# A change to a kernel

A Trainium2 kernel in raw Bass. Each change is traced through the code before it is run; then its result is given, and at the end why.

## The inputs

From the reference program:

~~~python
D_MODEL = 2048
BATCH = 1
SEQ = 256
DEPTH = 1
DEC_BATCH = 8
DEC_SEQ = 4
PAST_LEN = 2048
PAGE_SIZE = 128
N_HEADS = 16
N_KV_HEADS = 4
HEAD_DIM = 64
Q_GROUP = N_HEADS // N_KV_HEADS
ATTN_WIDTH = N_HEADS * HEAD_DIM
KV_WIDTH = N_KV_HEADS * HEAD_DIM
WINDOW = 128
ATTN_BLOCK = 128
ROPE_THETA = 10000.0
POOL_WINDOWS = (2, 4, 8, 16)
N_POOL_GROUPS = 4
POOL_WIDTH = D_MODEL // 2
POOL_GROUP = POOL_WIDTH // N_POOL_GROUPS
POOL_OUT_GROUP = D_MODEL // N_POOL_GROUPS
POOL_HIST = max(POOL_WINDOWS) - 1
IN_WIDTH = ATTN_WIDTH + 2 * KV_WIDTH + POOL_WIDTH + 2 * D_MODEL
PEER_HEADS = 8
N_KEYS = 128
N_EXPERTS = N_KEYS * N_KEYS
D_KEY = 256
HALF_KEY = D_KEY // 2
PEER_TOPK = 16
PEER_CHUNK = 128
ALPHA = (2.0 * DEPTH) ** 0.25
BETA = (8.0 * DEPTH) ** -0.25
LN_EPS = 1e-5
NEG_INF = -1e30
kernel_name = 'hybrid_pool_swa_peer_decode_step'
_drawn_inputs = setup_inputs
def setup_inputs(seed: int = 0) -> dict:
    key = jax.random.key(seed)
    ks = jax.random.split(key, 24)
    f32 = jnp.float32
    buf = min(WINDOW, PAST_LEN)
    nrm = lambda k, shape, scale: jax.random.normal(k, shape, f32) * scale
    return {
        'x_prompt': nrm(ks[0], (BATCH, SEQ, D_MODEL), 1.0),
        'x_sample': nrm(ks[1], (DEC_BATCH, DEC_SEQ, D_MODEL), 1.0),
        'cache_k': nrm(ks[2], (DEC_BATCH, buf, N_KV_HEADS, HEAD_DIM), 1.0),
        'cache_v': nrm(ks[3], (DEC_BATCH, buf, N_KV_HEADS, HEAD_DIM), 1.0),
        'state_pool': nrm(ks[4], (DEC_BATCH, POOL_HIST, POOL_WIDTH), 1.0),
        'w_in': nrm(ks[5], (D_MODEL, IN_WIDTH), D_MODEL ** -0.5),
        'b_in': nrm(ks[6], (IN_WIDTH,), 0.02),
        'attn_sinks': nrm(ks[7], (N_HEADS,), 0.5),
        'w_attn_br': nrm(ks[8], (ATTN_WIDTH, D_MODEL), ATTN_WIDTH ** -0.5),
        'w_pool': nrm(ks[9], (N_POOL_GROUPS, POOL_GROUP, POOL_OUT_GROUP), POOL_GROUP ** -0.5),
        'pool_scale': 1.0 + nrm(ks[10], (N_POOL_GROUPS, POOL_OUT_GROUP), 0.1),
        'w_out': nrm(ks[11], (D_MODEL, D_MODEL), BETA * D_MODEL ** -0.5),
        'ln1_g': 1.0 + nrm(ks[12], (D_MODEL,), 0.02),
        'ln1_b': nrm(ks[13], (D_MODEL,), 0.02),
        'w_query': nrm(ks[14], (D_MODEL, PEER_HEADS * D_KEY), D_MODEL ** -0.5),
        'sub_keys': nrm(ks[15], (PEER_HEADS, 2, N_KEYS, HALF_KEY), HALF_KEY ** -0.5),
        'peer_u': nrm(ks[16], (N_EXPERTS, D_MODEL), D_MODEL ** -0.5),
        'peer_v': nrm(ks[17], (N_EXPERTS, D_MODEL), BETA),
        'ln2_g': 1.0 + nrm(ks[18], (D_MODEL,), 0.02),
        'ln2_b': nrm(ks[19], (D_MODEL,), 0.02),
    }
def setup_inputs(seed=0):
    import zlib
    import numpy as np
    out = dict(_drawn_inputs(seed))
    spreads = {}
    factors = {'b_in': 2.763, 'attn_sinks': 8.0, 'ln2_g': 2.841, 'ln2_b': 2.912}
    for name, (base, spread) in spreads.items():
        noise = np.random.default_rng([zlib.crc32(name.encode()), seed]).standard_normal(out[name].shape)
        drawn = base * np.exp(spread * noise) if base else spread * noise
        out[name] = __import__('jax').numpy.asarray(drawn.astype(out[name].dtype))
    for name, factor in factors.items():
        out[name] = (out[name] * factor).astype(out[name].dtype)
    return out
~~~

## The kernel

This version passes the check below. Parts that the changes do not touch are left out, as marked.

~~~python
from contextlib import ExitStack
import numpy as np
import concourse.bass as bass
from concourse import mybir
F32 = mybir.dt.float32
F32R = mybir.dt.float32r
U32 = mybir.dt.uint32
ALU = mybir.AluOpType
ACT = mybir.ActivationFunctionType
AX_X = mybir.AxisListType.X
P = 128
D = 2048
# ... lines 13 to 15 left out
T = SEQ + NS
# ... lines 17 to 25 left out
ALPHA = 2.0 ** 0.25
EPS = 1e-5
NEG = -1e30
SCALE = HD ** -0.5
KT = D // P
HU = KT * P // 2
CH = 3
NHALF = 2 * PH
PHASES = {"u": (8, 1), "kv": (4, 1), "q": (8, 1), "gates": (32, 1), "pool": (2, 8), "attn": (8, 2),
          "out": (16, 1), "query": (16, 1), "peer_u": (128, 1), "peer_v": (128, 2)}
UNIT0, OUT0 = {}, {}
_u = _o = 0
for _name, (_n, _k) in PHASES.items():
    UNIT0[_name], OUT0[_name] = _u, _o
    _u += _n
    _o += _n * _k
UNITS = _u
ACT_EV0 = {"u": 0, "kv": 8, "q": 12, "gates": 20, "query": 52, "peer_u": 68}
# ... lines 44 to 51 stand in the diff
TG = TOKS * 8
ROT = (0, 1, 3, 4)
KEY_BANK = (2, 5)
TW = T + 8
CONST = {}
_c = 0
for _name, _n in (("ident", 128), ("cos", T), ("sin", T), ("mask", 2 * WIN), ("smask", WIN + NS),
                  ("ratio", PG * 16), ("iota", 128)):
    CONST[_name] = (_c, _c + _n)
    _c += _n
CONSTS = _c
VEC = {}
_c = 0
for _name, _n in (("b_in", 52), ("scale", 16), ("sink", 16), ("ssink", 4), ("g1", 16), ("b1", 16),
                  ("g2", 16), ("b2", 16)):
    VEC[_name] = (_c, _c + _n)
    _c += _n
VECS = _c
def const_table():
# ... lines 71 to 73 left out
    put("ident", np.eye(P))
# ... lines 75 to 105 left out
def layer(nc, xT, w_in, w_pool, w_attn, w_out, w_query, keysT, peer_u, peer_v, vecs, consts,
# ... lines 107 to 109 left out
    with ctx:
        def sb(name, shape, dt=F32):
            return ctx.enter_context(nc.sbuf_tensor(name, shape, dt))
        def sem(name):
            return ctx.enter_context(nc.semaphore(name))
# ... lines 115 to 124 left out
        ones = sb("ones", [P, P])
# ... lines 126 to 148 left out
        GG, o_front = carve(0, 32, T)
# ... lines 150 to 157 left out
        SIN = GG[:, 20:24, :].rearrange("p a t -> p (a t)").rearrange("p (a n) -> p a n", a=8)
        UOUT = GG[:, 30, 0:8 * NS]
        HOUT = GG[:, 31, 0:8 * HIST]
# ... lines 161 to 179 left out
        SQ = GG[:, 26:28, :]
        SUMF, SQF, FIRST, VAR, RS0, MEAN = (GG[:, n, :] for n in (22, 23, 24, 25, 28, 31))
# ... lines 182 to 190 left out
        LV, o = carve(o, CH, TOPK)
        LI, o = carve(o, CH, TOPK)
        X1, o = carve(o, CH, PH, TOPK)
        X2, o = carve(o, CH, PH, TOPK)
        GA, o = carve(o, CH, PH, TOPK)
        I1, o = carve(o, CH, PH, TOPK)
        I2, o = carve(o, CH, PH, TOPK)
        CS1, o = carve(o, CH, PH, 1)
        AB, o_ab = carve(o_st, 2, 8, T)
        GB, o_ab = carve(o_ab, 2, WITH, 8 * TG)
        assert o_ab == head
        I1T, o_ab = carve(max(o, o_ab + 6 * TOKS * P), T)
        I2T, o_ab = carve(o_ab, T)
        GS, o_ab = carve(o_ab, TOKS, P)
        ps = ctx.enter_context(nc.psum_tensor("ps", [P, 8, 512], F32))
        SB4 = ps[:, 2:6, :]
        TB = ps[:, 6, :]
        OB = ps[:, 7, :]
# ... lines 209 to 214 stand in the diff
            return cst[:, CONST[name][0]:CONST[name][1]]
        def V(name):
            return vec[:, VEC[name][0]:VEC[name][1]]
        loaded = [sem(f"half_loaded_{n}") for n in range(4)]
        hi_ready, lo_ready = sem("hi_ready"), sem("lo_ready")
        outs_done = sem("outs_done")
        ev_act, ev_dve = sem("evicted_by_act"), sem("evicted_by_dve")
        x_loaded = [sem(f"x_loaded_{n}") for n in range(4)]
        vec_in = sem("vec_in")
        x_hi, x_lo = sem("x_hi_ready"), sem("x_lo_ready")
        consts_in, caches_in, state_in, keys_in, x_again = (
            sem(n) for n in ("consts_in", "caches_in", "state_in", "keys_in", "x_again"))
        d_split, k_rope, q_rope = sem("pooled_split"), sem("k_rotated"), sem("q_rotated")
        q_side = sem("sample_q_side_by_side")
        dve = sem("dve_order")
        v_turned, v_copied = sem("v_turned"), sem("v_copied")
        sc_cache, sc_copied, sc_turned = sem("s_cache_scores"), sem("s_scores_copied"), sem("s_scores_turned")
        s_sm, s_exp, s_prob = sem("s_shifted"), sem("s_exp"), sem("s_probs")
# ... lines 233 to 238 left out
        ln_pe, ln_dve, n_aff, n_hi, n_lo = (sem(n) for n in (
            "ln_pe", "ln_dve", "ln_scaled", "h_hi", "h_lo"))
        n_full, y_affine = sem("h_ready"), sem("y_affine_by_dve")
        ln_mean, ln_pcentred = sem("ln_mean"), sem("ln_centred_by_pool")
        ln_centred, ln_var, ln_sqrt, y_normed = (sem(n) for n in (
            "ln_centred", "ln_variance", "ln_sqrt", "y_normed"))
# ... lines 245 to 255 left out
        ones_set = sem("ones_set")
        u_rows, state_set = sem("u_rows_gathered"), sem("pool_state_set")
        block = ctx.enter_context(nc.Block())
        def bc(ap, axis, n):
            a = ap.unsqueeze(axis)
            shape = list(a.shape)
            shape[axis] = n
            return a.broadcast_to(shape)
# ... lines 264 to 275 left out
        def gate_bank(j, t):
            return ps[:, 2 + 2 * (j % 2) + t // 2, 256 * (t % 2):256 * (t % 2) + 256].rearrange(
# ... lines 278 to 285 left out
        def norm_first(ve, own, link, n, done, take):
            def centre(e):
                ve.wait_ge(ev_dve, done + e + 1)
                ve.scalar_tensor_tensor(out=R[:, e, :], in0=TB[:, 0:T], scalar=-float(KT // 2), in1=R[:, e, :],
                                        op0=ALU.mult, op1=ALU.add).then_inc(shifted, 1)
            def add_sum(e):
# ... lines 292 to 296 left out
                if e < KT - 1:
                    marks["sum"] = own.inc(ve.tensor_tensor(SUM, SUM, R[:, e, :], ALU.add))
                else:
                    ve.tensor_tensor(SUMF, SUM, R[:, e, :], ALU.add).then_inc(ln_dve, 1)
            def add_square(e):
# ... lines 302 to 306 left out
                if e < KT - 1:
                    ve.tensor_tensor(SUMSQ, SUMSQ, SQ[:, e % 2], ALU.add).then_inc(sq_added, 1)
                else:
                    ve.tensor_tensor(SQF, SUMSQ, SQ[:, e % 2], ALU.add).then_inc(ln_dve, 1)
            def low(e):
                if n == 0:
                    ve.wait_ge(gr_hi, e + 1)
                    ve.scalar_tensor_tensor(out=bl[:, e, 0:T], in0=R[:, e, :], scalar=V("g1")[:, e:e + 1],
                                            in1=bh[:, e, 0:T].bitcast(F32), op0=ALU.mult, op1=ALU.subtract)\
                        .then_inc(gr_lo, 1)
            def finish(e):
                add_sum(e)
                add_square(e)
            marks = {}
            for e in range(2):
                take(e)
            ve.wait_ge(ev_dve, done + 2)
            ve.tensor_tensor(FIRST, R[:, 0, :], R[:, 1, :], ALU.add).then_inc(ln_dve, 1)
            for e in range(2, 4):
                take(e)
            ve.wait_ge(ln_pe, 3 * n + 1)
# ... lines 328 to 340 stand in the diff
            act.wait_ge(shifted, KT * n + e + 1)
            if e >= 2:
                act.wait_ge(sq_added, (KT - 1) * n + e - 1)
# ... lines 344 to 372 stand in the diff
                else:
                    ve.wait_ge(ln_centred, own_tiles.index(e) + 1)
                ve.tensor_tensor(R[:, e, :], R[:, e, :], RSTD, ALU.mult).then_inc(n_aff, 1)
                if e - 2 >= AFFINE:
                    affine(e - 2)
            for e in range(KT - 2, KT):
                affine(e)
        def norm_pool(pool):
            pool.wait_ge(ln_mean, 2)
# ... lines 382 to 389 stand in the diff
            pe.matmul(TB[:, 0:T], ones[:, :], FIRST, start=True, stop=True).then_inc(ln_pe, 1)
        def norm_sums(pe, n):
# ... lines 392 to 397 stand in the diff
                out = HO[c][r, P * (g // 2):P * (g // 2) + P]
                for kb, pr in enumerate(probs):
                    last = pe.matmul(out, VN[:, kb, g * HD:g * HD + HD], pr[:, g, :],
                                     start=(kb == 0), stop=(kb == len(probs) - 1))
            return last
        @block.sync
        def _(sp):
            def load(src, u0, i, j):
                for h in range(2):
                    sp.wait_ge(lo_ready, 2 * (u0 + j) + h - 3 + i * 4)
                    sp.dma_start(raw[:, j % 2, h * HU:h * HU + HU], src[:, h * HU:h * HU + HU])\
                        .then_inc(loaded[2 * (j % 2) + h], 16)
            def stream(src, u0, n, first=0):
                with sp.Fori(0, n // 2) as i:
                    for j in range(2):
                        load(src[first + 2 * i + j], u0, i, j)
            for n in range(4):
                sp.dma_start(R[:, 4 * n:4 * n + 4, :], xT[:, 4 * n:4 * n + 4, :]).then_inc(x_loaded[n], 16)
# ... lines 416 to 456 left out
            for e in range(0, KT, 2):
                if e < AFFINE:
                    sp.wait_ge(y_normed, e + 2)
                else:
                    sp.wait_ge(y_affine, e + 2 - AFFINE)
# ... lines 462 to 464 left out
        def _(pool):
            def lower_half(j, h, mark):
                pool.wait_ge(hi_ready, mark)
                s = slice(h * HU, h * HU + HU)
                pool.tensor_tensor(wl[:, j, s], raw[:, j, s], wh[:, j, s].bitcast(F32),
                                   ALU.subtract).then_inc(lo_ready, 1)
# ... lines 471 to 473 left out
            for n, (h, j) in enumerate(((0, 0), (0, 1), (1, 0), (1, 1))):
# ... lines 475 to 480 left out
        def _(act):
            def hi(phase, i, j):
# ... lines 483 to 485 left out
                for h in range(2):
                    act.wait_ge(loaded[2 * k + h], 16 * (UNIT0[phase] // 2 + (j + 1) // 2 + 1) + i * 8)
                    s = slice(h * HU, h * HU + HU)
                    act.activation(wh[:, k, s], raw[:, k, s], ACT.Copy).then_inc(hi_ready, 1)
# ... lines 490 to 499 left out
            for n in range(4):
                act.wait_ge(x_loaded[n], 16)
                act.activation(ah[:, 4 * n:4 * n + 4, :], R[:, 4 * n:4 * n + 4, :], ACT.Copy).then_inc(x_hi, 1)
                if n in (0, 1):
                    for j in range(2):
                        act.wait_ge(loaded[2 * j + n], 16)
                        s = slice(n * HU, n * HU + HU)
                        act.activation(wh[:, j, s], raw[:, j, s], ACT.Copy).then_inc(hi_ready, 1)
            act.wait_ge(vec_in, 16)
            act.activation(bh[:, :, T:T + 1], V("g1").unsqueeze(2), ACT.Copy).then_inc(gb_hi, 1)
            act.activation(bh[:, :, T + 1:T + 2], V("b1").unsqueeze(2), ACT.Copy).then_inc(gb_hi, 1)
            def ev_u(i, j):
                wait_out("u", i + j)
                bias = V("b_in")[:, bass.ds(i + j, 1)]
                act.activation(UP[:, bass.ds(i + j, 1), 16:16 + SEQ], ps[:, j:j + 1, 0:SEQ], ACT.Identity, bias=bias)
                act.activation(US[:, bass.ds(i + j, 1), :, 16:20].rearrange("p a b s -> p (a b) s"),
                               ps[:, j, SEQ:T].rearrange("p (b s) -> p b s", b=DB),
# ... lines 517 to 522 left out
            act.activation(HOUT.rearrange("p (a s) -> p a s", a=8), UP[:, :, 16 + SEQ - HIST:], ACT.Copy)\
                .then_inc(u_rows, 1)
            act.activation(UOUT.rearrange("p (a s) -> p a s", a=8 * DB),
                           US[:, :, :, 16:20].rearrange("p a b s -> p (a b) s"), ACT.Copy).then_inc(u_rows, 1)
            act.wait_ge(x_lo, 4)
            def ev_kv(i, j):
                wait_out("kv", i + j)
                act.activation(R[:, bass.ds(8 + i + j, 1), :], ps[:, j:j + 1, 0:T], ACT.Identity,
                               bias=V("b_in")[:, bass.ds(8 + i + j, 1)]).then_inc(ev_act, 1)
            def ev_q(i, j):
                wait_out("q", i + j)
                act.activation(R[:, bass.ds(i + j, 1), :], ps[:, j:j + 1, 0:T], ACT.Identity,
                               bias=V("b_in")[:, bass.ds(12 + i + j, 1)]).then_inc(ev_act, 1)
            def ev_gate(i, j):
                wait_out("gates", i + j)
                act.activation(GG[:, bass.ds(i + j, 1), :], ps[:, j % 2:j % 2 + 1, 0:T], ACT.Sigmoid,
# ... lines 539 to 548 left out
            for j in range(SAMPLE_UNITS):
                if j == 0:
                    act.wait_ge(v_turned, 1)
                    act.wait_ge(d_split, PG)
                    act.activation(VN, TB.rearrange("p (a b) -> p a b", a=2), ACT.Copy).then_inc(v_copied, 1)
                    act.activation(VS[0:NS, :], OB[0:NS, 0:KW], ACT.Copy).then_inc(v_copied, 1)
                if j == 3:
                    act.wait_ge(sc_cache, 1)
                    act.activation(CS, ps[:, 2, :].rearrange("p (a b) -> p a b", a=4), ACT.Copy)\
# ... lines 558 to 562 left out
                if j == 6:
                    act.wait_ge(s_pt, 1)
                    act.activation(CS, TB.rearrange("p (a b) -> p a b", a=4), ACT.Copy).then_inc(s_ptc, 1)
                    act.activation(SM[0:NS, 0:2, :].rearrange("p a b -> p (a b)"),
                                   ps[0:NS, 2, :], ACT.Copy).then_inc(s_ptc, 1)
                hi("gates", 0, j)
                if j == 7:
                    act.wait_ge(s_pv, 1)
                    for odd in range(2):
                        act.activation(own_rows(bh, odd), own_cols(odd), ACT.Copy).then_inc(s_oh, 1)
                ev_gate(0, j)
            def attn_out(m, c):
                act.wait_ge(h_pv, 2 * m + c + 1)
                act.activation(o_tiles(bh, m, c), HO[c].rearrange("p (a b) -> p a b", a=2), ACT.Copy)\
                    .then_inc(h_oh, 1)
            with act.Fori(0, QG) as m:
                first = SAMPLE_UNITS + HEAD_UNITS * m
                for j in range(HEAD_UNITS):
# ... lines 581 to 584 left out
                            act.activation(buf[:, :, 0:n], buf[:, :, 0:n], ACT.Exp).then_inc(h_exp, 1)
                            act.activation(SX[:, 1, 4 * c:4 * c + 4], SX[:, 1, 4 * c:4 * c + 4],
                                           ACT.Exp).then_inc(h_exp, 1)
                    if j in (3, 4, 5):
                        n = j - 3
                        act.wait_ge(h_pt, 3 * m + n + 1)
                        dst = (CS, PS[:, 0], PS[:, 1])[n]
                        act.activation(dst, TB.rearrange("p (a b) -> p a b", a=4), ACT.Copy).then_inc(h_ptc, 1)
                    hi("gates", first, j)
                    if j == 5:
                        attn_out(m, 0)
                    ev_gate(first, j)
                attn_out(m, 1)
            act.dma_start(k_shift, k_nat[:, DS:, :]).then_inc(stored, 16)
            act.dma_start(v_shift, vc[DS:, :, :]).then_inc(stored, 16)
            act.dma_start(st_shift, st_nat[:, DS:, :]).then_inc(stored, 16)
            for j in range(2):
                hi("pool", 0, j)
# ... lines 603 to 614 stand in the diff
                               bias=gb[:, l % 2, 1:2]).then_inc(ev_act, 1)
                g, b = V("g1")[:, l:l + 1], V("b1")[:, l:l + 1]
                act.wait_ge(n_aff, l + 1)
                act.activation(ah[:, l, :], R[:, l, :], ACT.Identity, scale=g, bias=b).then_inc(n_hi, 1)
                act.wait_ge(n_hi, l + 1)
                act.activation(R[:, l, :], R[:, l, :], ACT.Identity, scale=g, bias=b).then_inc(n_full, 1)
            for l in range(1, NHALF):
                hi("query", l - l % 2, l % 2)
                ev_query(l - 1)
            ev_query(NHALF - 1)
            def ev_peer(i, j):
                wait_out("peer_u", 8 * i + j)
                if j % 4 == 0:
                    act.wait_ge(a_stored[j // 4], 16 * i + 1)
                act.activation(ST[:, j // 4, j % 4, :], ps[:, j % 2, 0:T], ACT.Gelu).then_inc(ev_act, 1)
            def store_half(i, half):
                act.wait_ge(ev_act, ACT_EV0["peer_u"] + 8 * i + 4 * half + 4)
                act.dma_start(a_dram[2 * i + half], ST[:, half, :, :].rearrange("p e t -> p (e t)"))\
# ... lines 633 to 646 left out
                        store_half(i, 0)
                    ev_peer(i, j)
                store_half(i, 1)
            act.wait_ge(sc_ev, NHALF + 2)
            with act.Fori(0, BEFORE - 1) as i:
                peer_block(i)
            act.wait_ge(r_exp_in, 1)
            act.activation(CV, CV, ACT.Exp).then_inc(r_exp, 1)
            with act.Fori(BEFORE - 1, BEFORE + 1) as i:
                peer_block(i)
            with act.Fori(1, WITH) as i:
                peer_block(BEFORE + i, i - 1)
            peer_block(BEFORE + WITH, WITH - 1)
            with act.Fori(BEFORE + WITH + 1, BLOCKS) as i:
                peer_block(i)
            with act.Fori(0, 60) as i:
                for j in range(2):
                    hi("peer_v", 2 * i, j)
# ... lines 665 to 675 stand in the diff
                               bias=V("b2")[:, e:e + 1]).then_inc(y_normed, 1)
        @block.vector
        def _(ve):
            own = Tally(dve)
            def link(instruction):
                ve.wait_ge(dve, own.inc(instruction))
            for s in (h_prob, h_ol, g_ev):
                ve.sem_inc(s, 1)
            ve.memset(tiny[:, :], 0.0)
            ve.memset(ones[:, :], 1.0 / D).then_inc(ones_set, 1)
            ve.wait_ge(ones_set, 1)
            for n in range(4):
                ve.wait_ge(x_hi, n + 1)
                s = slice(4 * n, 4 * n + 4)
                ve.tensor_tensor(al[:, s, :], R[:, s, :], ah[:, s, :].bitcast(F32), ALU.subtract).then_inc(x_lo, 1)
            for n, name in enumerate(("g1", "b1")):
                ve.wait_ge(gb_hi, n + 1)
                ve.tensor_tensor(bl[:, :, T + n:T + n + 1], V(name).unsqueeze(2),
                                 bh[:, :, T + n:T + n + 1].bitcast(F32), ALU.subtract).then_inc(gb_lo, 1)
# ... lines 695 to 702 left out
            for g in range(PG):
                t = slice(2 * g, 2 * g + 2)
                src = (UP[:, t], US[:, t])
                for level in range(g + 1):
# ... lines 707 to 709 left out
                    ve.tensor_tensor(dst[0][:, :, lo:], src[0][:, :, lo:], src[0][:, :, lo - step:-step], ALU.add)
                    link(ve.tensor_tensor(dst[1][:, :, :, lo:], src[1][:, :, :, lo:],
                                          src[1][:, :, :, lo - step:-step], ALU.add))
                    src = dst
                link(ve.tensor_tensor(src[0][:, :, 16:32], src[0][:, :, 16:32], bc(ratio[:, g, :], 1, 2), ALU.mult))
                w = 1.0 / (2 << g)
                ve.scalar_tensor_tensor(out=PD[:, :, 0:SEQ], in0=src[0][:, :, 16:], scalar=w,
                                        in1=UP[:, t, 16:], op0=ALU.mult, op1=ALU.subtract)
                for k in range(2):
                    last = ve.scalar_tensor_tensor(
                        out=PD[:, k, SEQ:T].rearrange("p (b s) -> p b s", b=DB), in0=src[1][:, k, :, 16:],
                        scalar=w, in1=US[:, 2 * g + k, :, 16:], op0=ALU.mult, op1=ALU.subtract)
                link(last)
                link(ve.tensor_copy(bh[:, t, 0:T], PD))
                ve.tensor_tensor(bl[:, t, 0:T], PD, bh[:, t, 0:T].bitcast(F32), ALU.subtract).then_inc(d_split, 1)
                ve.wait_ge(d_split, g + 1)
            angles = ps[:, 4, 0:T], ps[:, 5, 0:T]
            for bank, name in zip(angles, ("cos", "sin")):
                link(ve.tensor_copy(bank, C(name)))
            def rope(a, b, t0, t1, n, done):
                cos, sin = (bc(t, 1, n) for t in angles)
                ve.tensor_tensor(t0, b, sin, ALU.mult)
                link(ve.tensor_tensor(t1, a, sin, ALU.mult))
                ve.tensor_tensor(a, a, cos, ALU.mult)
                link(ve.tensor_tensor(b, b, cos, ALU.mult))
                ve.tensor_tensor(a, a, t0, ALU.subtract)
                last = ve.tensor_tensor(b, b, t1, ALU.add)
# ... lines 737 to 745 left out
            def softmax(buf, n, sink, x, shifted):
                link(ve.tensor_reduce(SX[:, 0, x], buf[:, :, 0:n], AX_X, ALU.max))
                link(ve.tensor_tensor(SX[:, 0, x], SX[:, 0, x], sink, ALU.max))
                ve.tensor_tensor(SX[:, 1, x], sink, SX[:, 0, x], ALU.subtract).then_inc(shifted, 1)
                ve.tensor_tensor(buf[:, :, 0:n], buf[:, :, 0:n], bc(SX[:, 0, x], 2, n), ALU.subtract)\
                    .then_inc(shifted, 1)
            def divide(buf, n, x, exped, value, done):
                ve.wait_ge(exped, value)
                link(ve.tensor_reduce(SX[:, 2, x], buf[:, :, 0:n], AX_X, ALU.add))
                link(ve.tensor_tensor(SX[:, 2, x], SX[:, 2, x], SX[:, 1, x], ALU.add))
                link(ve.reciprocal(SX[:, 3, x], SX[:, 2, x]))
                ve.tensor_tensor(buf[:, :, 0:n], buf[:, :, 0:n], bc(SX[:, 3, x], 2, n), ALU.mult)\
# ... lines 758 to 780 left out
            ve.scalar_tensor_tensor(out=SM[:, :, 0:WIN], in0=TB.rearrange("p (a b) -> p a b", a=4), scalar=SCALE,
                                    in1=bc(mask[:, 0:WIN], 1, 4), op0=ALU.mult, op1=ALU.add)
            link(ve.scalar_tensor_tensor(out=SM[:, :, WIN:WIN + NS], in0=SB4[:, :, 256:256 + NS], scalar=SCALE,
                                         in1=bc(mask[:, WIN:], 1, 4), op0=ALU.mult, op1=ALU.add))
# ... lines 785 to 787 left out
            for odd in range(2):
                ve.tensor_tensor(own_rows(bl, odd), own_cols(odd), own_rows(bh, odd).bitcast(F32), ALU.subtract)\
                    .then_inc(s_ol, 1)
            join_halves(QS, lambda r, half: R[r, half:half + 1, :]).then_inc(h_q, 1)
            with ve.Fori(0, QG) as m:
                own.start(m, 2 * 6)
                sink = V("sink")[:, bass.ds(4 * m, 4)]
                for c, n in ((0, WIN), (1, 2 * WIN)):
# ... lines 796 to 798 left out
                    link(ve.scalar_tensor_tensor(
                        out=buf[:, :, 0:n], in0=SB4[:, :, 0:WIN] if c == 0 else SB4[:, :, WIN:3 * WIN],
                        scalar=SCALE, in1=bc(C("mask")[:, 2 * WIN - n:], 1, 4), op0=ALU.mult, op1=ALU.add))
# ... lines 802 to 805 left out
                for c in range(2):
                    ve.wait_ge(h_oh, 2 * m + c + 1)
                    ve.tensor_tensor(o_tiles(bl, m, c), HO[c].rearrange("p (a b) -> p a b", a=2),
                                     o_tiles(bh, m, c).bitcast(F32), ALU.subtract).then_inc(h_ol, 1)
                own.stop(QG)
            for o in range(16):
                ve.wait_ge(outs_done, OUT0["pool"] + o + 2)
                ve.scalar_tensor_tensor(out=GG[:, o, :], in0=ps[:, ROT[o % 4], 0:T], scalar=V("scale")[:, o:o + 1],
                                        in1=GG[:, o, :], op0=ALU.mult, op1=ALU.mult).then_inc(ev_dve, 1)
            ve.wait_ge(ev_dve, 16)
            with ve.Fori(0, 4) as i:
                own.start(i, 4 * 3)
                for j in range(4):
                    o = 4 * i + j
                    ve.wait_ge(outs_done, OUT0["attn"] + o + 2)
                    m = ps[:, ROT[j]:ROT[j] + 1, 0:T]
                    link(ve.tensor_tensor(m, m, GG[:, bass.ds(16 + o, 1), :], ALU.mult))
                    link(ve.tensor_tensor(m, m, GG[:, bass.ds(o, 1), :], ALU.add))
                    link(ve.tensor_copy(ah[:, bass.ds(o, 1), :], m))
                    ve.tensor_tensor(al[:, bass.ds(o, 1), :], m, ah[:, bass.ds(o, 1), :].bitcast(F32),
                                     ALU.subtract).then_inc(ev_dve, 1)
                own.stop(4)
            ve.wait_ge(x_again, 16)
            def take_out(e):
                ve.wait_ge(outs_done, OUT0["out"] + e + 2)
                ve.scalar_tensor_tensor(out=R[:, e, :], in0=R[:, e, :], scalar=ALPHA, in1=ps[:, e % 2, 0:T],
# ... lines 832 to 838 stand in the diff
            def key_scores_copy(l):
                ve.wait_ge(r_pe, l + 1)
                ve.tensor_copy(SC[:, 0:2, l, :], ps[:, KEY_BANK[l % 2], 0:256].rearrange("p (c n) -> p c n", c=2))
                ve.tensor_copy(SC[0:NS, 2, l, :], ps[0:NS, KEY_BANK[l % 2], 256:384]).then_inc(sc_ev, 1)
            def ev_query(l):
                a = ps[:, ROT[l % 4], :]
                ve.wait_ge(outs_done, OUT0["query"] + l + 2)
                if l >= 2:
                    ve.wait_ge(ev_act, ACT_EV0["query"] + l - 1)
                link(ve.tensor_copy(gb[:, l % 2, :], a[:, T:T + 2]))
                link(ve.scalar_tensor_tensor(out=QT[:, l % 2, :], in0=MEAN, scalar=gb[:, l % 2, 0:1],
                                             in1=a[:, 0:T], op0=ALU.mult, op1=ALU.subtract))
                ve.tensor_tensor(QT[:, l % 2, :], QT[:, l % 2, :], RSTD, ALU.mult).then_inc(q_normed, 1)
            def h_tile(e):
                link(ve.tensor_tensor(R[:, e, :], R[:, e, :], LNP[0], ALU.subtract))
                ve.tensor_tensor(R[:, e, :], R[:, e, :], RSTD, ALU.mult).then_inc(n_aff, 1)
            def h_low(e):
                ve.wait_ge(n_full, e + 2)
                ve.tensor_tensor(al[:, e:e + 2, :], R[:, e:e + 2, :], ah[:, e:e + 2, :].bitcast(F32),
                                 ALU.subtract).then_inc(n_lo, 1)
# ... lines 859 to 869 left out
            ve.tensor_scalar(R[:, :, :], R[:, :, :], ALPHA, None, ALU.mult).then_inc(y_init, 1)
# ... lines 871 to 895 left out
            with ve.Fori(0, PH) as h:
                own.start(h, CH + 15)
                for c in range(CH):
                    a = TV[:, c, bass.ds(2 * h, 1), :].rearrange("p a n -> p (a n)")
                    b = TV[:, c, bass.ds(2 * h + 1, 1), :].rearrange("p a n -> p (a n)")
                    mark = own.inc(ve.tensor_tensor(LS[:, c, :].rearrange("p (a b) -> p a b", a=16),
                                                    bc(a, 2, 16), bc(b, 1, 16), ALU.add))
# ... lines 903 to 912 left out
            ve.tensor_tensor(flat(CV), flat(CV), flat(CS1).broadcast_to([P, CH * PH, TOPK]), ALU.subtract)\
# ... lines 914 to 922 left out
            for c in range(CH):
                for half, (x, out) in enumerate(((X1, I1), (X2, I2))):
                    e4 = picked.rearrange("p (h k) j -> p h k j", h=PH)
                    ks = bc(bc(iota16, 1, PH), 2, TOPK)
                    link(ve.tensor_tensor(e4, bc(x[:, c], 3, 16), ks, ALU.is_equal))
                    names = TI[:, c].rearrange("p (h s) j -> p s h j", s=2)[:, half]
                    link(ve.tensor_tensor(e4, e4, bc(names, 2, TOPK), ALU.mult))
                    link(ve.tensor_reduce(out[:, c].rearrange("p h k -> p (h k)"), picked, AX_X, ALU.add))
            ve.wait_ge(r_exp, 1)
            link(ve.tensor_reduce(flat(CS1).rearrange("p a b -> p (a b)"), flat(CV), AX_X, ALU.add))
            link(ve.reciprocal(CS1, CS1))
            ve.tensor_tensor(flat(GA), flat(CV), flat(CS1).broadcast_to([P, CH * PH, TOPK]), ALU.mult)\
                .then_inc(r_idx, 1)
            for n, dst in enumerate((I1T, I2T, gT[:, :])):
                ve.wait_ge(r_pe, NHALF + n + 1)
                link(ve.tensor_copy(dst, ps[:, 4 + n, 0:T]))
            link(ve.tensor_copy(gh[:, :], gT[:, :]))
            link(ve.tensor_tensor(gl[:, :], gT[:, :], gh[:, :].bitcast(F32), ALU.subtract))
            e1, marks = ps[:, 6, :].rearrange("p (t e) -> p t e", t=TOKS), {}
            iotas = ps[:, 7, :].rearrange("p (t e) -> p t e", t=TOKS)
            link(ve.tensor_copy(iotas, bc(C("iota"), 1, TOKS)))
# ... lines 944 to 949 left out
            def one_hots(i, j):
                ve.tensor_tensor(OH[:, j % 2, 0], iotas, spread(I2T, i, j), ALU.is_equal)
                ve.wait_ge(dve, marks["e1"])
                for half, g in enumerate((gh, gl)):
                    last = ve.tensor_tensor(OH[:, j % 2, 1 + half], e1, spread(g, i, j).bitcast(F32), ALU.mult)
                last.then_inc(oh_ready, 1)
            def gate_step(i, j, ahead):
                n = 8 * i + j
                ve.wait_ge(r_pe, NHALF + 3 + n + 1)
                both = ps[:, 2 + 2 * (j % 2):4 + 2 * (j % 2), :].rearrange("p b (t s e) -> p (b t) s e", t=2, s=2)
# ... lines 960 to 967 left out
                ve.tensor_tensor(to[:, :, :, TOKS * j:TOKS * j + TOKS].rearrange("p a e t -> p t (a e)"),
                                 both[:, :, 0, :], GS, ALU.add).then_inc(g_ev, 1)
# ... lines 970 to 981 left out
            def gate(s, e):
                a = AB[:, s, e, :].rearrange("p (w t) -> p w t", w=WITH)
                g = GB[:, s].rearrange("p w (e t) -> p w e t", e=8)[:, :, e, :]
                link(ve.tensor_tensor(a, a, g, ALU.mult))
                link(ve.tensor_copy(bh[:, 8 * s + e, 0:T], AB[:, s, e, :]))
                ve.tensor_tensor(bl[:, 8 * s + e, 0:T], AB[:, s, e, :], bh[:, 8 * s + e, 0:T].bitcast(F32),
                                 ALU.subtract).then_inc(act_ready, 1)
            def take(o, j, i):
                ve.wait_ge(outs_done, OUT0["peer_v"] + i + o + 2)
                ve.tensor_tensor(R[:, j, :], R[:, j, :], ps[:, ROT[o % 4], 0:T], ALU.add).then_inc(ev_dve, 1)
# ... lines 992 to 994 left out
                gate(0, e)
            ve.wait_ge(y_init, 1)
            def v_block(i, s):
                ve.wait_ge(blk_in[1 - s], 64 * (i + s + 1))
                ve.wait_ge(outs_done, OUT0["peer_v"] + 32 * i + 16 * s + 1)
                gate(1 - s, 0)
                for u in range(8):
                    if u < 7:
                        gate(1 - s, u + 1)
                    for j in range(2):
                        take(16 * s + 2 * u + j, 2 * u + j, 32 * i)
            with ve.Fori(0, BLOCKS // 2 - 1) as i:
                own.start(i, 32)
                for s in range(2):
                    v_block(i, s)
                own.stop(BLOCKS // 2 - 1)
            v_block(BLOCKS // 2 - 1, 0)
            def take_last(e):
# ... lines 1013 to 1021 stand in the diff
                out = ps[:, bank, 0:cols]
                for n, (t, k) in enumerate(tiles):
                    w = wh[:, slot, t * P:t * P + P]
                    if t % 8 == 0:
                        pe.wait_ge(hi_ready, 2 * u + t // 8 + 1)
                    if m_wait:
                        pe.wait_ge(m_wait[0], m_wait[1] + n + 1)
                    pe.matmul(out, w, mh(k), start=(n == 0), stop=False)
                    pe.matmul(out, w, ml(k), start=False, stop=False)
                for n, (t, k) in enumerate(tiles):
                    if t % 8 == 0:
                        pe.wait_ge(lo_ready, 2 * u + t // 8 + 1)
                    last = pe.matmul(out, wl[:, slot, t * P:t * P + P], mh(k), start=False,
                                     stop=(n == len(tiles) - 1))
                last.then_inc(outs_done, 1)
            def a_op(t):
                return lambda k: t[:, k, 0:T]
            FULL = [(k, k) for k in range(KT)]
# ... lines 1040 to 1049 left out
            def together(mh, ml, come, groups):
                passes = ((wh, mh), (wh, ml), (wl, mh))
                def step(j, k, n):
# ... lines 1053 to 1057 left out
                    last = pe.matmul(ps[:, j, 0:T], w[:, j, k * P:k * P + P], m[:, k, :],
# ... lines 1059 to 1080 left out
            for c in range(2):
                for v in range(2):
                    pe.transpose(TB[:, (2 * c + v) * P:(2 * c + v + 1) * P], V2[:, v, c * P:c * P + P], ident)
            for v in range(2):
                last = pe.transpose(OB[0:NS, v * P:v * P + P], V2[:, v, SEQ:T], ident)
            last.then_inc(v_turned, 1)
            for j in range(SAMPLE_UNITS):
                if j == 3:
                    pe.wait_ge(q_side, 1)
                    pe.wait_ge(caches_in, 32)
                    for b in range(DB):
                        out = ps[:, 2, :].rearrange("p (n b i) -> p n b i", n=HEADS, b=DB)[:, :, b, :]
# ... lines 1093 to 1096 left out
                if j == 4:
                    pe.wait_ge(sc_copied, 1)
                    pe.wait_ge(v_copied, 2)
                    for g in range(KVH):
                        pe.transpose(TB[:, g * P:g * P + P], CS[:, g, :], ident)
# ... lines 1102 to 1107 left out
                if j == 6:
                    pe.wait_ge(s_prob, 1)
                    for g in range(KVH):
                        pe.transpose(TB[:, g * P:g * P + P], SM[:, g, 0:WIN], ident)
                    for g in range(KVH):
                        last = pe.transpose(ps[0:NS, 2, g * P:g * P + P], SM[:, g, WIN:WIN + NS], ident)
# ... lines 1114 to 1129 left out
            with pe.Fori(0, QG) as m:
                first = SAMPLE_UNITS + HEAD_UNITS * m
                for j in range(HEAD_UNITS):
# ... lines 1133 to 1142 left out
                    if j in (3, 4, 5):
# ... lines 1144 to 1148 left out
                        for g in range(KVH):
                            last = pe.transpose(TB[:, g * P:g * P + P], src[:, g, kb * P:kb * P + P], ident)
# ... lines 1151 to 1189 left out
            def first_queries(j, ks):
                u = UNIT0["query"] + j
                for n, (w, m) in enumerate(((wh, bh), (wh, bl), (wl, bh))):
                    for k in ks:
# ... lines 1194 to 1197 left out
                        last = pe.matmul(ps[:, ROT[j], 0:T + 2], w[:, j, k * P:k * P + P], m[:, k, 0:T + 2],
# ... lines 1199 to 1205 left out
            def key_scores(l, j):
# ... lines 1207 to 1210 left out
                for c, n in ((0, P), (1, P), (2, NS)):
                    last = pe.matmul(ps[0:n, b:b + 1, c * P:c * P + P], QT[:, j, c * P:c * P + n], rhs,
# ... lines 1213 to 1216 left out
            for j in range(2):
                pe.wait_ge(ev_dve, DVE_EV0["out"] + KT - 1 + j)
                first_queries(j, early)
                if j == 0:
                    norm_sums(pe, 0)
# ... lines 1222 to 1240 left out
            for j in range(8):
                if j == 7:
                    pe.wait_ge(r_idx, NHALF + PH + 1)
                    for src, dst in ((I1, ps[:, 4, :]), (I2, ps[:, 5, :]), (GA, ps[:, 6, :])):
                        for c, n in ((0, P), (1, P), (2, NS)):
                            last = pe.transpose(dst[:, c * P:c * P + n],
                                                src[0:n, c].rearrange("p h k -> p (h k)"), ident[0:n, 0:n])
# ... lines 1248 to 1262 left out
            with pe.Fori(BEFORE + WITH, BLOCKS) as i:
                for j in range(8):
                    u_unit(8 * i, j)
            pe.wait_ge(ev_act, ACT_EV0["peer_u"] + 128)
            pe.wait_ge(act_ready, 8)
            def v_unit(i, s, j):
                pairs("peer_v", 16 * i + 8 * s, j,
                      lambda k: bh[:, 8 * s + k, 0:T], lambda k: bl[:, 8 * s + k, 0:T])
            with pe.Fori(0, BLOCKS // 2 - 1) as i:
                for s in range(2):
                    pe.wait_ge(act_ready, 16 * i + 8 * s + 8)
                    for j in range(8):
                        v_unit(i, s, j)
            pe.wait_ge(act_ready, 8 * BLOCKS - 8)
            with pe.Fori(0, 4) as n:
                for j in range(2):
                    pairs("peer_v", 112 + 2 * n, j, a_op(bh), a_op(bl))
            pe.wait_ge(act_ready, 8 * BLOCKS)
            for j in range(8):
# ... lines 1282 to 1288 stand in the diff
           w_pool, pool_scale, w_out, ln1_g, ln1_b, w_query, sub_keys, peer_u, peer_v, ln2_g, ln2_b):
    import concourse.bacc as bacc
    from concourse.bass_utils import run_bass_kernel_spmd
    r = np.arange(32)
    halves = [np.concatenate([h * HD + 32 * s + r for h in hs])
              for hs in [[QG * g + m for g in range(KVH)] for m in range(QG)] for s in range(2)]
    keys = [AW + np.concatenate([g * HD + 32 * s + r for g in range(KVH)]) for s in range(2)]
    cols = np.concatenate([np.arange(AW + 2 * KW, AW + 2 * KW + PW), *keys, np.arange(AW + KW, AW + 2 * KW),
                           *halves, np.arange(AW + 2 * KW + PW, w_in.shape[1])])
    rows = np.concatenate([(QG * (2 * gh + gl) + m) * HD + np.arange(HD)
                           for gh in range(2) for m in range(QG) for gl in range(2)])
    x = np.concatenate([np.asarray(x_prompt).reshape(SEQ, D), np.asarray(x_sample).reshape(NS, D)])
    (cache_k, cache_v, state_pool, w_in, b_in, attn_sinks, w_attn_br, w_pool, pool_scale, w_out, ln1_g, ln1_b,
     w_query, sub_keys, peer_u, peer_v, ln2_g, ln2_b) = (np.asarray(a) for a in (
         cache_k, cache_v, state_pool, w_in, b_in, attn_sinks, w_attn_br, w_pool, pool_scale, w_out, ln1_g,
         ln1_b, w_query, sub_keys, peer_u, peer_v, ln2_g, ln2_b))
    unit = KT * P
    st = np.zeros((P, 8, 16 + DB * 16), np.float32)
# ... lines 1307 to 1310 left out
        np.repeat(attn_sinks.reshape(KVH, QG).T, NS, axis=0),
        ln1_g.reshape(KT, P).T, ln1_b.reshape(KT, P).T, ln2_g.reshape(KT, P).T, ln2_b.reshape(KT, P).T], axis=1)
# ... lines 1313 to 1349 left out
~~~

## The check

Each version is built for the chip and then run in the instruction-level simulator with its race detector on. The run must end, and the outputs must be finite and agree with the reference within bounds. A version can fail by a data race, a semaphore race, a deadlock, NaN or inf, wrong values, a read of memory that it has not written, or a refusal by the build. The simulator fills memory that was never written with NaN and refuses most reads of bytes that still belong to an earlier tile. The race detector takes semaphore waits and drains, with what follows from them, as order. Queue order serves between TensorE's matmuls and transposes, except in the row-tile case below; on another engine it does not order a compute instruction's write after an earlier compute instruction's read, whatever the distance. It also counts as data races, when nothing orders them, two engines on one PSUM bank and 32-partition quadrant, reads included; two matmuls from different row tiles of one tiling mode into one bank and quadrant; and two Pool instructions in which different Q7 cores both read or both write the same 16 partitions, the cores being counted from each operand's start partition. A wait on an engine's compute instruction covers its earlier compute instructions. Most reads of SBUF or PSUM bytes last written under another tensor's name are refused, padding included.

## Change 1, to the kernel above

~~~diff
--- before.py
+++ after.py
@@ -44,8 +44,9 @@
 DVE_EV0 = {"pool": 0, "attn": 16, "out": 32, "peer_v": 48}
 SAMPLE_UNITS = 8
 HEAD_UNITS = (32 - SAMPLE_UNITS) // QG
-POOL_PAIRS = range(1, 8)
-AFFINE = 12
+POOL_PAIRS = range(2, 8)
+AFFINE = 14
+TOK3 = T // 3
 BLOCKS = 16
 BEFORE, WITH = 5, 9
 TOKS = T // (WITH * 8)
@@ -209,6 +210,9 @@
         SUM, SUMSQ = ps[:, 2, 0:T], ps[:, 5, 0:T]
         LNP = (OB[:, 0:T], ps[:, 2, 0:T])
         TMP, RSTD = ps[:, 5, 0:T], TB[:, 0:T]
+        STAT = ps[0:TOK3, 3, 0:3], ps[0:TOK3, 4, 0:3]
+        S3 = GG[0:TOK3, 29, 128:158].rearrange("p (n c) -> p n c", c=3)
+        ONE, DIAG = GG[0:TOK3, 29, 0:P], GG[0:TOK3, 30, :].rearrange("p (c t) -> p c t", c=3)
         HO = (OB[:, 0:256], OB[:, 256:512])
         ident = cst[:, CONST["ident"][0]:CONST["ident"][1]]
         def C(name):
@@ -328,13 +332,15 @@
             for e in range(4):
                 centre(e)
             for e in range(4, KT):
+                if e > 6:
+                    finish(e - 1)
                 take(e)
                 centre(e)
-                for f in {4: (0, 1), 5: (2, 3)}.get(e, (e - 2,)):
+                for f in {4: (0, 1), 5: (2, 3), 6: (4, 5)}.get(e, ()):
                     finish(f)
+                for f in {4: (0, 1), 5: (2, 3), 6: (4, 5)}.get(e, (e - 1,) if e < KT - 1 else ()):
                     low(f)
-            for e in range(KT - 2, KT):
-                finish(e)
+            finish(KT - 1)
             for e in range(KT - 2, KT):
                 low(e)
         def norm_tile(act, n, e):
@@ -344,29 +350,47 @@
             act.activation(SQ[:, e % 2], R[:, e, :], ACT.Square).then_inc(squared, 1)
             if n == 0:
                 act.activation(bh[:, e, 0:T], R[:, e, :], ACT.Copy, scale=V("g1")[:, e:e + 1]).then_inc(gr_hi, 1)
-        def norm_stats(ve, link, n):
-            ve.wait_ge(ln_pe, 3 * n + 2)
+        def norm_stats(ve, link):
+            ve.wait_ge(ln_pe, 2)
             ve.tensor_copy(MEAN, LNP[0]).then_inc(ln_mean, 1)
-            ve.wait_ge(ln_mean, n + 1)
+            ve.wait_ge(ln_mean, 1)
             link(ve.tensor_tensor(VAR, LNP[0], MEAN, ALU.mult))
-            ve.wait_ge(ln_pe, 3 * n + 3)
+            ve.wait_ge(ln_pe, 3)
             ve.scalar_tensor_tensor(out=TMP, in0=LNP[1], scalar=EPS, in1=VAR, op0=ALU.add, op1=ALU.subtract)\
                 .then_inc(ln_var, 1)
-            ve.wait_ge(ln_sqrt, n + 1)
+            ve.wait_ge(ln_sqrt, 1)
             link(ve.reciprocal(RSTD, VAR))
             link(ve.tensor_copy(RS0, RSTD))
             link(ve.tensor_tensor(VAR, RSTD, RS0, ALU.mult))
             link(ve.scalar_tensor_tensor(out=VAR, in0=TMP, scalar=-0.5, in1=VAR, op0=ALU.mult, op1=ALU.mult))
             link(ve.scalar_tensor_tensor(out=RSTD, in0=VAR, scalar=1.5, in1=RSTD, op0=ALU.add, op1=ALU.mult))
-        def norm_last(ve):
+        def norm_last(ve, link):
             by_pool = [2 * p + j for p in POOL_PAIRS for j in range(2)]
             own_tiles = [e for e in range(KT) if e not in by_pool]
             def affine(e):
                 ve.wait_ge(n_aff, KT + e + 1)
                 ve.tensor_scalar(R[:, e, :], R[:, e, :], V("g2")[:, e:e + 1], V("b2")[:, e:e + 1],
                                  ALU.mult, ALU.add).then_inc(y_affine, 1)
-            for e in own_tiles:
+            def centre(e):
                 ve.tensor_tensor(R[:, e, :], R[:, e, :], LNP[0], ALU.subtract).then_inc(ln_centred, 1)
+            mean, var, dev, rs, w = (S3[:, n] for n in (0, 1, 2, 3, 4))
+            ve.wait_ge(ln_pe, 3 + 2)
+            link(ve.tensor_copy(mean, STAT[0]))
+            link(ve.tensor_tensor(w, mean, mean, ALU.mult))
+            ve.wait_ge(ln_pe, 3 + 3)
+            ve.scalar_tensor_tensor(out=var, in0=STAT[1], scalar=EPS, in1=w, op0=ALU.add, op1=ALU.subtract)\
+                .then_inc(ln_var, 1)
+            ve.wait_ge(ln_mean, 2)
+            centre(own_tiles[0])
+            ve.wait_ge(ln_sqrt, 2)
+            link(ve.reciprocal(rs, dev))
+            link(ve.tensor_tensor(w, rs, rs, ALU.mult))
+            link(ve.scalar_tensor_tensor(out=w, in0=w, scalar=-0.5, in1=var, op0=ALU.mult, op1=ALU.mult))
+            link(ve.scalar_tensor_tensor(out=rs, in0=w, scalar=1.5, in1=rs, op0=ALU.add, op1=ALU.mult))
+            ve.tensor_tensor(DIAG, bc(ident[0:TOK3, 0:TOK3], 1, 3), bc(rs, 2, TOK3), ALU.mult).then_inc(ln_dve, 1)
+            for e in own_tiles[1:]:
+                centre(e)
+            ve.wait_ge(ln_pe, 3 + 4)
             for e in range(KT):
                 if e in by_pool:
                     ve.wait_ge(ln_pcentred, by_pool.index(e) // 2 + 1)
@@ -382,8 +406,8 @@
             for p in POOL_PAIRS:
                 r = R[:, 2 * p:2 * p + 2, :]
                 pool.tensor_tensor(r, r, bc(MEAN, 1, 2), ALU.subtract).then_inc(ln_pcentred, 1)
-        def norm_act(act, n):
-            act.wait_ge(ln_var, n + 1)
+        def norm_act(act):
+            act.wait_ge(ln_var, 1)
             act.activation(VAR, TMP, ACT.Sqrt).then_inc(ln_sqrt, 1)
         def norm_c(pe, n):
             pe.wait_ge(ln_dve, 3 * n + 1)
@@ -392,6 +416,17 @@
             for k, total in enumerate((SUMF, SQF)):
                 pe.wait_ge(ln_dve, 3 * n + 2 + k)
                 pe.matmul(LNP[k], ones[:, :], total, start=True, stop=True).then_inc(ln_pe, 1)
+        def last_sums(pe):
+            for k, total in enumerate((SUMF, SQF)):
+                pe.wait_ge(ln_dve, 3 + 2 + k)
+                if k == 0:
+                    pe.matmul(LNP[0], ones[:, :], total, start=True, stop=True)
+                for c in range(3):
+                    last = pe.matmul(STAT[k][:, c:c + 1], total[:, c * TOK3:c * TOK3 + TOK3],
+                                     ones[:, 0:1], start=True, stop=True)
+                last.then_inc(ln_pe, 1)
+            pe.wait_ge(ln_dve, 3 + 4)
+            pe.matmul(RSTD, ONE, DIAG.rearrange("p c t -> p (c t)"), start=True, stop=True).then_inc(ln_pe, 1)
         def values(pe, c, probs):
             for g in range(KVH):
                 r = slice(64 * (g % 2), 64 * (g % 2) + 64)
@@ -603,12 +638,11 @@
             units("attn", 8, 0, lambda i, j: None)
             for l in range(KT):
                 hi("out", l - l % 2, l % 2)
-                for e in {4: (0, 1), 5: (2, 3)}.get(l, (l - 2,) if l > 5 else ()):
+                for e in {4: (0, 1), 5: (2, 3), 6: (4, 5)}.get(l, (l - 1,) if l > 6 else ()):
                     norm_tile(act, 0, e)
-            norm_tile(act, 0, KT - 2)
             hi("query", 0, 0)
             norm_tile(act, 0, KT - 1)
-            norm_act(act, 0)
+            norm_act(act)
             def ev_query(l):
                 act.wait_ge(q_normed, l + 1)
                 act.activation(QT[:, l % 2, :], QT[:, l % 2, :], ACT.Identity, scale=-1.0,
@@ -665,11 +699,13 @@
             for u in range(8):
                 if u < 7:
                     hi("peer_v", 120 + u - u % 2, u % 2)
-                for e in range(max(2 * u - 4, 0), max(2 * u - 2, 0)):
+                for e in {2: range(5)}.get(u, (2 * u - 1, 2 * u) if u > 2 else ()):
                     norm_tile(act, 1, e)
-            for e in range(KT - 4, KT):
-                norm_tile(act, 1, e)
-            norm_act(act, 1)
+            norm_tile(act, 1, KT - 1)
+            act.wait_ge(ln_pe, 3 + 2)
+            act.activation(MEAN, LNP[0], ACT.Copy).then_inc(ln_mean, 1)
+            act.wait_ge(ln_var, 2)
+            act.activation(S3[:, 2], S3[:, 1], ACT.Sqrt).then_inc(ln_sqrt, 1)
             for e in range(AFFINE):
                 act.wait_ge(n_aff, KT + e + 1)
                 act.activation(R[:, e, :], R[:, e, :], ACT.Identity, scale=V("g2")[:, e:e + 1],
@@ -832,7 +868,7 @@
                                         op0=ALU.mult, op1=ALU.add).then_inc(ev_dve, 1)
             ve.wait_ge(ev_dve, DVE_EV0["attn"] + KT)
             norm_first(ve, own, link, 0, DVE_EV0["out"], take_out)
-            norm_stats(ve, link, 0)
+            norm_stats(ve, link)
             ve.sem_inc(sc_ev, 1)
             ve.memset(SC[:, 2], 0.0).then_inc(sc_ev, 1)
             ve.wait_ge(sc_ev, 2)
@@ -1013,9 +1049,9 @@
                 ve.wait_ge(outs_done, OUT0["peer_v"] + 16 * (BLOCKS - 1) + e + 2)
                 ve.tensor_tensor(R[:, e, :], R[:, e, :], ps[:, ROT[e % 4], 0:T], ALU.add).then_inc(ev_dve, 1)
             ve.wait_ge(act_ready, 8 * BLOCKS)
+            link(ve.memset(ONE, 1.0))
             norm_first(ve, own, link, 1, DVE_EV0["peer_v"] + 16 * (BLOCKS - 1), take_last)
-            norm_stats(ve, link, 1)
-            norm_last(ve)
+            norm_last(ve, link)
         @block.tensor
         def _(pe):
             def product(bank, slot, tiles, mh, ml, u, m_wait=None, cols=T):
@@ -1282,7 +1318,7 @@
                 v_unit(BLOCKS // 2 - 1, 1, j)
                 if j == 1:
                     norm_c(pe, 1)
-            norm_sums(pe, 1)
+            last_sums(pe)
 def _axes(a, shape, order):
     return np.ascontiguousarray(a.reshape(shape).transpose(order))
 def kernel(x_prompt, x_sample, cache_k, cache_v, state_pool, w_in, b_in, attn_sinks, w_attn_br,
~~~

### Trace

1. Hunks in order.
 - Constants: `POOL_PAIRS` becomes 2..7, `AFFINE` 14, and `TOK3` = 288/3 = 96.
 - Names: `STAT` is on PSUM banks 3 and 4, rows 0:96, columns 0:3. `S3` and `ONE` are in GG slot 29, and `DIAG` is GG slot 30.
 - `norm_first`: `finish` and `low` are reordered.
 - `norm_stats` and `norm_act` serve norm 0 only.
 - `norm_last` does its own per-token statistics.
 - `last_sums`: new matmuls, on `ln_dve` and `ln_pe`.
 - ACT: `norm_tile` calls move. ACT now writes `MEAN` and increments `ln_mean`, then takes a Sqrt within `S3`.
 - DVE: `memset(ONE)` before the second `norm_first`.
 - PE tail: `last_sums(pe)`.

2. Does every tile get one `finish` and one `low`? At e=4, `finish` takes 0,1; at e=5, 2,3; at e=6, 4,5. From e=7, `if e > 6: finish(e - 1)` gives 6, and so on up to e=15 giving 14. Then `finish(KT - 1)` gives 15. `low` gives 0..5, then 6..13 at e=7..14, nothing at e=15, and 14,15 in the tail. Both are complete and ascending, so the counts of `gr_lo`, `sq_added` and `ln_dve` hold.

3. Does `add_sum(e-1)` still see a finished `centre(e-1)`? Lines 292 to 296 are left out. In the old tail `finish(15)` followed `centre(15)` with only the square of tile 14 between, so the old distance of two tiles was not what ordered it. The distance-one form is nothing new for that helper; its unseen wait is not guessed at further.

4. Deadlock in norm 0? `hi` at l waits `loaded` with (j+1)//2, so it prepares unit l+1.
 - l=4: tiles 0,1 need centres 0,1.
 - l=5: tiles 2,3 need `sq_added` 1,2, from finish 0,1 at DVE e=4. That needs out 4, prepared at l=3.
 - l=6: tiles 4,5 need `sq_added` 3,4, from e=5.
 - l=7: tile 6 needs centre 6 and `sq_added` 5, both at e=6. DVE at e=7 first does finish 6, which needs just that tile, then take 7, whose unit was prepared at l=6.
 - l=15: tile 14 needs centre 14 and finish 12, both before DVE's finish 14.
 - Tile 15, after `hi("query", 0, 0)`, needs centre 15 and finish 13. That `hi` can at most need out 15, whose bank was freed by take 13.
 There is no cycle.

5. Deadlock in norm 1? Unit 120+u yields outputs 2u and 2u+1, and `hi` at u prepares unit 121+u.
 - u=2: tiles 0..4. Tile 4 needs centre 4 (unit 122, prepared at u=1) and `sq_added` 3, which is finish 2 at DVE e=5. That iteration first does take 5, from the same unit 122. Finish 3 needs tile 3, which needs only finish 1.
 - u=3: tiles 5,6. Output 6 is unit 123, prepared at u=2.
 - u=4: tile 8 needs unit 124, prepared at u=3, and finish 6, which follows tile 6.
 - u=7: tiles 13,14 come from units 126 and 127, the latter prepared at u=6.
 - Tile 15 follows.
 PE needs banks from four outputs back, already taken. `norm_c(pe, 1)` needs only takes 0,1. This drains.

6. Semaphore values. `ln_dve`: 3 from norm 0, then FIRST 4, SUMF 5, SQF 6, DIAG 7. The PE waits are 4, 5, 6, 7. `ln_pe`: 3, then 4 by `norm_c`, 5 and 6 by the `last.then_inc` of each STAT group, 7 by RSTD. DVE waits 5, 6, 7 and ACT waits 5. `ln_mean` is raised once by DVE in norm 0 and once by ACT, long after `ve.wait_ge(ln_mean, 1)` was met, so no wait can be met by either increment. `ln_var` 2 is DVE's and `ln_sqrt` 2 ACT's.

7. Are banks 3 and 4 free for STAT? `ROT` holds 3 and 4, and the last takes, e=14 and 15, read them. PE writes STAT only after `ln_dve` 5, carried by SUMF, which follows take 15 on DVE; a wait covers earlier instructions. During the group for k=1, PE writes bank 4 while DVE reads bank 3 and ACT reads bank 7. These are distinct. DVE reads bank 4 only after `ln_pe` 6.

8. Three `start=True` matmuls go into one bank. The Trainium skill's PSUM page says `first_mm` clears written bits, not data, and the other columns keep their values. None accumulates, so all three columns survive.

9. Bank 7 has two readers, ACT's `act.activation(MEAN, LNP[0], ACT.Copy)` and DVE's `centre`. `ve.wait_ge(ln_mean, 2)` stands before the first centre, so ACT is done. Bank 6: DVE's TB reads in `centre(e)` of `norm_first` precede DIAG, and PE waits 7 before writing RSTD; DVE reads it after `ln_pe` 7.

10. Arithmetic. `STAT[k][:, c]` has lhsT [128,96] and rhs [128,1] of 1/2048, so row t holds token 96c+t. `var` = E[x²]+eps−mean² and `dev` its root. The Newton step gives rs·(1.5−0.5·rs²·var). DIAG[k,c,t] = ident[k,t]·rs[k,c]. ONE [96,128] sums it to out[p,96c+t] = rs[t,c]. The columns match T = 288.

11. Operands. S3 is 30 columns, so n=10, c=3. Each DVE instruction has at most one PSUM input and everything starts at partition 0. Outputs are fp32, and 288 columns fit a bank. K=96 and M=96 start at 0; no row-tile pair shares a bank in flight.

12. Same-engine hazards in `norm_last`. Each chained write goes through `link`. `var` is read after `ln_sqrt` 2, which ACT raises after `ln_var` 2. `dev` is ordered likewise. `rs` is linked before DIAG.

13. Who else holds GG slots 29 and 30? The stats use 22 to 28 and 31. UOUT sat in 30, but the gates overwrote it. The peer-phase overlay offsets are left out. `ve.wait_ge(act_ready, 8 * BLOCKS)` before the memset covers DVE's own earlier accesses and the AB/GB data they waited for. Mean, var, dev, rs, w, ONE and DIAG are all written before being read.

14. Tile split. `by_pool` = 4..15 and own tiles are 0..3. Pool waits `ln_mean` 2, which through ACT, `ln_pe` 5 and SUMF covers every earlier read of R. DVE's affine runs on 14 and 15 only, since e−2 never reaches 14 in the loop. SP waits `y_affine` 2 at e=14 and `y_normed` 14 at e=12. Both are reached.

15. Nothing printed fails. The riskiest new access is the PE write of STAT into banks 3 and 4, just read by `take_last`; `pe.wait_ge(ln_dve, 3 + 2 + k)` closes it. What remains is the unseen overlay of slots 29 and 30 and the unseen wait in `add_sum`. The forecast is a pass.

Verdict before the run: it passes the check (chance of passing: 83 in 100).

### Result

The version passed the check.

## Why change 1 passed

A near version failed with a data race:

~~~text
PsumBankConflict: PSUM bank conflict (core 0): DVE READ(ps) and the earlier PE WRITE(ps) both use PSUM bank 3, partitions 0-31, and nothing orders them: the earlier instruction is PE instruction #17344 and engine DVE is only synchronized with PE instructions through #17341.
Prior Instruction I-11247 :  PE Matmult out=[dt.float32@ps_set+1541:[[4096, 96], [1, 1]]] in=[dt.float32@ones_set:[[128, 128], [1, 1]], dt.float32@F_set+6816:[[15975, 128], [1, 96]]] start_tensor_calc=True stop_tensor_calc=True tile_size=(128, 128) tile_position=(0, 0)  update:S[ln_pe]++1
[cut]
~~~

From that version to this one:

~~~diff
--- before.py
+++ after.py
@@ -211,5 +211,5 @@
         LNP = (OB[:, 0:T], ps[:, 2, 0:T])
         TMP, RSTD = ps[:, 5, 0:T], TB[:, 0:T]
-        STAT = ps[0:TOK3, 3, 0:6]
+        STAT = ps[0:TOK3, 3, 0:3], ps[0:TOK3, 4, 0:3]
         S3 = GG[0:TOK3, 29, 128:158].rearrange("p (n c) -> p n c", c=3)
         ONE, DIAG = GG[0:TOK3, 29, 0:P], GG[0:TOK3, 30, :].rearrange("p (c t) -> p c t", c=3)
@@ -376,9 +376,10 @@
             mean, var, dev, rs, w = (S3[:, n] for n in (0, 1, 2, 3, 4))
             ve.wait_ge(ln_pe, 3 + 2)
-            link(ve.tensor_copy(mean, STAT[:, 0:3]))
+            link(ve.tensor_copy(mean, STAT[0]))
             link(ve.tensor_tensor(w, mean, mean, ALU.mult))
             ve.wait_ge(ln_pe, 3 + 3)
-            ve.scalar_tensor_tensor(out=var, in0=STAT[:, 3:6], scalar=EPS, in1=w, op0=ALU.add, op1=ALU.subtract)\
+            ve.scalar_tensor_tensor(out=var, in0=STAT[1], scalar=EPS, in1=w, op0=ALU.add, op1=ALU.subtract)\
                 .then_inc(ln_var, 1)
+            ve.wait_ge(ln_mean, 2)
             centre(own_tiles[0])
             ve.wait_ge(ln_sqrt, 2)
@@ -422,5 +423,5 @@
                     pe.matmul(LNP[0], ones[:, :], total, start=True, stop=True)
                 for c in range(3):
-                    last = pe.matmul(STAT[:, 3 * k + c:3 * k + c + 1], total[:, c * TOK3:c * TOK3 + TOK3],
+                    last = pe.matmul(STAT[k][:, c:c + 1], total[:, c * TOK3:c * TOK3 + TOK3],
                                      ones[:, 0:1], start=True, stop=True)
                 last.then_inc(ln_pe, 1)
~~~

The weakest place is DVE reading one statistic while PE writes the next. PE runs straight from the k=0 group to k=1, held only by `pe.wait_ge(ln_dve, 3 + 2 + k)`; nothing makes it wait for `link(ve.tensor_copy(mean, STAT[0]))`. What keeps the two apart is `STAT = ps[0:TOK3, 3, 0:3], ps[0:TOK3, 4, 0:3]`: the mean is in bank 3, the mean square in bank 4.

In the near version both were columns of `ps[0:TOK3, 3, 0:6]`. The reported write `ps_set+1541` is 3·512+5, so bank 3, column 5: k=1, c=2. Its input `F_set+6816` is 23·288+192, the third 96-token slice of SQF. DVE was synchronized through #17341 and the write is #17344, three later, which fits the k=1 group of three matmuls. The message does not name the read; likely it is `tensor_copy(mean, STAT[:, 0:3])`, behind `ve.wait_ge(ln_pe, 3 + 2)`.

The deciding rule, from the message and the PSUM page, is that two engines may not use one bank and 32-partition quadrant unordered, even at disjoint columns.

The added `ve.wait_ge(ln_mean, 2)` orders DVE's `centre` after ACT's copy of `LNP[0]` in bank 7. The near run reported only bank 3, so that line's own effect is not run.

On a chip. No chip run of this version is shown, and a pass in the simulator leaves that open.

The trace in hindsight. The forecast was right. Step 7 decided it: while PE writes bank 4 for k=1, DVE reads bank 3. Step 9 closed the bank 7 pair of readers.

Step 3 is false: "with only the square of tile 14 between". In the old code `finish(13)`, `low(13)` in norm 0, and `finish(14)` stood between `centre(15)` and `finish(15)`. So "The distance-one form is nothing new" is false too: now `finish(15)` follows `centre(15)` directly.

Step 3's wait in `add_sum`, part of `hi` in steps 4 and 5, and the overlay of GG slots 29 and 30 in step 13 rested on left-out lines. The pass settles these doubts for the simulator only.

To carry over. When a matmul result is split into groups that another engine reads as each one finishes, check that the next group's writes go to a different PSUM bank from the one being read, or wait for that read; disjoint columns of one bank are not enough.
